# A change to a kernel

A Trainium2 kernel in raw Bass. Each change is traced through the code before it is run; then its result is given, and at the end why.

## The inputs

From the reference program:

~~~python
D_MODEL = 1024
BATCH = 1
SEQ = 512
DEPTH = 1
DEC_BATCH = 1
DEC_SEQ = 32
PAST_LEN = 256
CHUNK = 64
POOL_WIDTH = 512
POOL_GROUPS = 4
POOL_GROUP_DIM = POOL_WIDTH // POOL_GROUPS
POOL_WINDOWS = (2, 4, 8, 16)
POOL_STATE = max(POOL_WINDOWS) - 1
SB_HEADS = 8
SB_HEAD_DIM = 64
SB_WIDTH = SB_HEADS * SB_HEAD_DIM
Q_BLOCK = 128
D_FF = 4 * D_MODEL
PLE_DIM = 256
IN_WIDTH = POOL_WIDTH + 3 * SB_WIDTH + 2 * D_MODEL
EPS = 1e-6
kernel_name = "stickbreak_pool_hybrid_step"
_drawn_inputs = setup_inputs
def setup_inputs(seed: int = 0) -> dict:
    key = jax.random.key(seed)
    ks = jax.random.split(key, 24)
    f32 = jnp.float32
    def nrm(k, shape, scale):
        return jax.random.normal(k, shape, f32) * scale
    return {
        "x_prompt": nrm(ks[0], (BATCH, SEQ, D_MODEL), 1.0),
        "x_sample": nrm(ks[1], (DEC_BATCH, DEC_SEQ, D_MODEL), 1.0),
        "cache_k": nrm(ks[2], (DEPTH, DEC_BATCH, PAST_LEN, SB_HEADS, SB_HEAD_DIM), 1.0),
        "cache_v": nrm(ks[3], (DEPTH, DEC_BATCH, PAST_LEN, SB_HEADS, SB_HEAD_DIM), 1.0),
        "state_pool": nrm(ks[4], (DEPTH, DEC_BATCH, POOL_STATE, POOL_WIDTH), 1.0),
        "p_prompt": nrm(ks[5], (DEPTH, BATCH, SEQ, PLE_DIM), 1.0),
        "p_sample": nrm(ks[6], (DEPTH, DEC_BATCH, DEC_SEQ, PLE_DIM), 1.0),
        "g_mix": 1.0 + nrm(ks[7], (DEPTH, D_MODEL), 0.05),
        "w_in": nrm(ks[8], (DEPTH, D_MODEL, IN_WIDTH), D_MODEL ** -0.5),
        "b_gate": nrm(ks[9], (DEPTH, 2 * D_MODEL), 0.1),
        "w_pool_grp": nrm(ks[10], (DEPTH, POOL_GROUPS, POOL_GROUP_DIM, POOL_GROUP_DIM), POOL_GROUP_DIM ** -0.5),
        "pool_scale": 1.0 + nrm(ks[11], (DEPTH, POOL_WIDTH), 0.1),
        "w_pool_up": nrm(ks[12], (DEPTH, POOL_WIDTH, D_MODEL), POOL_WIDTH ** -0.5),
        "w_sb_up": nrm(ks[13], (DEPTH, SB_WIDTH, D_MODEL), SB_WIDTH ** -0.5),
        "w_out": nrm(ks[14], (DEPTH, D_MODEL, D_MODEL), D_MODEL ** -0.5),
        "g_mlp": 1.0 + nrm(ks[15], (DEPTH, D_MODEL), 0.05),
        "w_up": nrm(ks[16], (DEPTH, D_MODEL, D_FF), D_MODEL ** -0.5),
        "w_down": nrm(ks[17], (DEPTH, D_FF, D_MODEL), D_FF ** -0.5),
        "g_ple": 1.0 + nrm(ks[18], (DEPTH, D_MODEL), 0.05),
        "w_ple_gate": nrm(ks[19], (DEPTH, D_MODEL, D_MODEL), D_MODEL ** -0.5),
        "w_ple_proj": nrm(ks[20], (DEPTH, PLE_DIM, D_MODEL), PLE_DIM ** -0.5),
        "g_final": 1.0 + nrm(ks[21], (D_MODEL,), 0.05),
    }
def setup_inputs(seed=0):
    import zlib
    import numpy as np
    out = dict(_drawn_inputs(seed))
    spreads = {}
    factors = {'b_gate': 2.691, 'g_ple': 23.213}
    for name, (base, spread) in spreads.items():
        noise = np.random.default_rng([zlib.crc32(name.encode()), seed]).standard_normal(out[name].shape)
        drawn = base * np.exp(spread * noise) if base else spread * noise
        out[name] = __import__('jax').numpy.asarray(drawn.astype(out[name].dtype))
    for name, factor in factors.items():
        out[name] = (out[name] * factor).astype(out[name].dtype)
    return out
~~~

## The kernel

This version passes the check below. Parts that the changes do not touch are left out, as marked.

~~~python
from contextlib import ExitStack
import numpy as np
import concourse.bass as bass
from concourse import mybir
ALU = mybir.AluOpType
ACT = mybir.ActivationFunctionType
F32 = mybir.dt.float32
F32R = mybir.dt.float32r
P = 128
D_MODEL = 1024
SEQ = 512
DEC = 32
PAST = 256
TOK = SEQ + DEC
HALF = TOK // 2
HEADS = 8
DH = 64
PAIRS = HEADS * DH // P
# ... lines 19 to 21 left out
D_FF = 4 * D_MODEL
PLE = 256
EPS = 1e-6
KT = D_MODEL // P
QB = SEQ // P
S1_PER = 8
POOL_SQUARES = KT // 2
# ... lines 29 to 31 left out
CHUNKS = D_FF // D_MODEL
# ... lines 33 to 36 left out
W_RING = 4
RAW_RING = 2
AHEAD = W_RING - 1
N_GRP = T_MIX
N_VS = N_GRP + GROUPS + KT // 2
N_POOL = [N_GRP + GROUPS + m + (m >= KT // 2) for m in range(KT)]
N_ATT = N_GRP + GROUPS + KT + 1
# ... lines 44 to 49 stand in the diff
IN_X = (True, False, True, False, True, False, True)
OPENS = (True, True, False, False, False, True, False)
BY_ACT = (True, True, True, False, False, False, False)
UP_GROUPS = 2 * CHUNKS
LOADS = SIDES
ADDED = {"S1": ("A21", "A22"), "S2": ("A11", "S1"), "S3": ("A21", "A11"), "S4": ("A12", "S2")}
QUARTERS = ("A11", "A21", "A22", "A12")
RAW_BUFS = 10
def stage_results():
# ... lines 59 to 72 left out
    seq.append((("stat3",), 0, False))
# ... lines 74 to 95 left out
LOAD = {name: n for n, name in enumerate(STAGED_LOADS)}
# ... lines 97 to 99 left out
    return T_MLP + 16 * CHUNKS + 5 * (g - UP_GROUPS) + QUARTERS.index(what)
def stored_tile(name):
    if name[0] == "down":
        return T_MLP + 16 * name[1] + 8 + name[2]
    if name[0] == "proj":
# ... lines 105 to 110 stand in the diff
ZS = HEADS * DEC
PADW = STATE + SEQ + STATE + DEC
U_PROMPT = STATE
U_STATE = STATE + SEQ
U_SAMPLE = U_STATE + STATE
# ... lines 116 to 126 left out
def results_by(t):
# ... lines 128 to 137 left out
    if t < T_PLE:
        c, j = divmod(t - T_MLP, T_CHUNK)
        return NTH[("up", 2 * c + j // T_UP, j % T_UP) if j < 2 * T_UP else ("down", c, j - 2 * T_UP)] + 1
    g, j = divmod(t - T_PLE, T_UP + 1)
    return NTH[("ple", g, j) if j < T_UP else ("proj", KT // 2 * g + KT // 2 - 1)] + 1
STAGED = stage_results()
NTH = {name: N_OUT + i for i, (name, _, _) in enumerate(STAGED)}
# ... lines 145 to 151 left out
def hybrid_step_kernel(nc, w_tiles, x_t, p_t, ck_t, cv, state_t, w_grp, vecs,
                       y_t, k_t, v_t, pool_t):
    ctx = ExitStack()
    with ctx:
        def sb(name, shape, dt=F32):
            return ctx.enter_context(nc.sbuf_tensor(name, shape, dt))
        def sem(name):
            return ctx.enter_context(nc.semaphore(name))
        xt = sb("xt", [P, KT, TOK])
        rn = sb("rn", [P, TOK])
# ... lines 162 to 167 stand in the diff
        w_lo = sb("w_lo", [P, W_RING, KT, P], F32R)
        b_hi = sb("b_hi", [P, KT * TOK], F32R)
        b_base = nc.sbuf_base - KT * TOK * 4
# ... lines 171 to 177 stand in the diff
        def at(part, name, shape, dt=F32):
            t = nc.alloc_sbuf_tensor_at(name, shape, dt, offset=place[part])
            place[part] += 4 * int(np.prod(shape[1:]))
            return t
        a_hi = at(0, "a_hi", [P, KT * TOK], F32R)
        a_lo = at(0, "a_lo", [P, KT * TOK], F32R)
        gates = at(0, "gates", [P, 2 * KT, TOK])
        upad = at(1, "upad", [P, GROUPS, PADW])
        ysb = at(1, "ysb", [P, PAIRS, TOK])
        ckt = at(1, "ckt", [P, PAIRS, PAST])
        cvn = at(1, "cvn", [P, PAST // P, HEADS * DH])
        mean0 = [at(1, "mean0_hi", [P, TOK], F32R), at(1, "mean0_lo", [P, TOK], F32R)]
# ... lines 190 to 196 stand in the diff
        u_hi = at(0, "u_hi", [P, 7, KT // 2, HALF], F32R)
        u_lo = at(0, "u_lo", [P, 7, KT // 2, HALF], F32R)
        h_of = at(0, "h_of", [P, 2, 2, TOK])
        raw_more = at(1, "raw_more", [P, RAW_BUFS - RAW_RING, D_MODEL])
        assert place[0] == base + MIXER and place[1] <= base + MIXER + ATTEND
        h_two = nc.alloc_sbuf_tensor_at("h_two", [P, 2, 2, TOK], F32, offset=b_base + 4 * TOK * 4)
        psum = ctx.enter_context(nc.psum_tensor("psum", [P, 8, 512], F32))
        g_mix, g_mlp, g_ple, g_fin, bgate, pscale = (
# ... lines 205 to 210 left out
        def result(n):
            s = result_slot(n)
            return psum[:, 2 * s:2 * s + 2, 0:HALF]
        def pair_result(j, i):
            return result(j if isinstance(i, int) and i == 0 else S1_PER + j)
        flat = psum[:, 4:7, :].rearrange("p a c -> p (a c)")
        z_ps = flat[:, 0:Z_COLS]
        o_ps = psum[:, 7, :]
        zs_ps = psum[:, 4, :]
        zs2_ps = psum[0:DEC, 5, 0:ZS]
        os_ps = psum[:, 6, 0:ZS]
        QOF, KOF, VOF, SOF, GOF = 0, TOK, 2 * TOK, 2 * TOK + SEQ, KT * TOK - GROUPS * P
# ... lines 223 to 229 left out
        work_s2 = work[0:DEC, 2 * ZS:3 * ZS]
        vsn = work[0:DEC, 3 * ZS:3 * ZS + HEADS * DH]
        acc = work[:, 0:TOK]
        var = work[:, TOK:2 * TOK]
        parts = h_of[:, :, :, :].rearrange("p f n t -> p (f n t)").rearrange("p (s c) -> p s c", c=HALF)
# ... lines 235 to 240 left out
        def slot(n):
            return psum[:, 2 * slot_of(n):2 * slot_of(n) + 2, 0:HALF]
        def made(g, half, token_half):
            h = h_two if g == UP_GROUPS + 1 else h_of
            return h[:, half, :, token_half * HALF:(token_half + 1) * HALF]
# ... lines 246 to 251 stand in the diff
        vec_in = sem("vec_in")
        grp_in = sem("grp_in")
        past_in = sem("past_in")
        state_in = sem("state_in")
        half_in = [sem("half_in0"), sem("half_in1")]
# ... lines 257 to 271 left out
        full = sem("full")
# ... lines 273 to 277 left out
        sq_done = sem("sq_done")
# ... lines 279 to 281 left out
        log_done = sem("log_done")
        root_done = sem("root_done")
# ... lines 284 to 312 left out
        mix_done = sem("mix_done")
        bhi_done = sem("bhi_done")
        blo_done = sem("blo_done")
        res_done = sem("res_done")
        hhi_done = sem("hhi_done")
        hlo_done = sem("hlo_done")
# ... lines 319 to 325 stand in the diff
            b = raw_at(n)
            return 16 * ((n + RAW_RING) // RAW_BUFS + (T_MLP // RAW_RING - 1 + b if b < RAW_RING else 1))
        def sum_in(what):
            return {"S1": s1_in, "S2": s2_in, "S3": s3_in, "S4": s4_in}[what]
        def source(t):
# ... lines 331 to 349 left out
        def _(sp):
            first = (("w", 0), ("x", 0), ("x", 1), ("w", 1), ("x", 2), ("x", 3), ("x", 4), ("w", 2), ("x", 5),
                     ("x", 6), ("x", 7))
            for what, n in first:
                if what == "x":
                    sp.dma_start(xt[:, n, :], x_t[n, :, :]).then_inc(x_in[n], 16)
                elif n < 2:
                    part = slice(n * D_MODEL // 2, (n + 1) * D_MODEL // 2)
                    sp.dma_start(raw[:, 0, part], w_tiles[0, :, part]).then_inc(half_in[n], 16)
                else:
                    sp.dma_start(raw[:, 1, :], w_tiles[1, :, :]).then_inc(raw_in[1], 16)
            with sp.Fori(1, T_OUT // RAW_RING + 1) as r:
                for s in range(RAW_RING):
                    sp.wait_ge(wlo_done, r * RAW_RING + (s - RAW_RING + 1))
                    sp.dma_start(raw[:, s, :], w_tiles[r * RAW_RING + s, :, :]).then_inc(raw_in[s], 16)
            def wait_free(n):
                if n < RAW_BUFS - RAW_RING:
                    sp.wait_ge(yblo_done, 2)
                elif n < RAW_BUFS:
                    sp.wait_ge(wlo_done, T_MLP - RAW_RING + raw_at(n) + 1)
                else:
                    name = STAGED_LOADS[n - RAW_BUFS]
                    if name[0] == "down":
                        sp.wait_ge(wlo_done, t_down(name[1], name[2]) + 1)
                    elif name[0] == "p":
                        sp.wait_ge(ptlo_done, name[1] + 1)
                    elif name[0] == "proj":
                        sp.wait_ge(wlo_done, t_ple(name[1], T_UP) + 1)
                    else:
                        g, what = name
                        if what in ("S1", "S2"):
                            sp.wait_ge((s2_in if what == "S1" else s4_in)[g % 2], 16 * (g // 2 + 1))
                        sp.wait_ge(wlo_done, t_group(g, SIDES.index(what)) + 1)
            def staged(n):
                name = STAGED_LOADS[n]
                wait_free(n)
                if name[0] == "p":
                    sp.dma_start(raw_buf(n)[:, 0:TOK], p_t[:, name[1], :]).then_inc(raw_in[raw_at(n)], 16)
                else:
                    sp.dma_start(raw_buf(n), w_tiles[stored_tile(name), :, :]).then_inc(raw_in[raw_at(n)], 16)
            for j, t in enumerate(range(T_OUT + RAW_RING, T_MLP)):
                sp.wait_ge(wlo_done, t - RAW_RING + 1)
                sp.dma_start(raw[:, t % RAW_RING, :], w_tiles[t, :, :]).then_inc(raw_in[t % RAW_RING], 16)
                for n in range(2 * j, min(2 * j + 2, RAW_BUFS - RAW_RING)):
# ... lines 394 to 402 stand in the diff
            pool.memset(ident[:, :], 0.0).then_inc(base_made, 1)
            pool.memset(work[:, 0:P], -1.0).then_inc(base_made, 1)
            pool.memset(work[:, P:2 * P], -1.0).then_inc(base_made, 1)
            for n in range(STATE + 1):
                pool.memset(invc[:, n:n + 1], 1.0 / (n + 1)).then_inc(const_made, 1)
# ... lines 408 to 410 left out
            pool.affine_select(out=ident[:, :], in_=ident[:, :], compare_op=ALU.not_equal, fill=1.0,
# ... lines 412 to 414 left out
            pool.tensor_copy(negone[:, :], work[:, P:2 * P]).then_inc(const_made, 1)
            pool_own_count = [0]
            def link(ins):
                pool_own_count[0] += 1
                ins.then_inc(pool_own, 1)
                pool.wait_ge(pool_own, pool_own_count[0])
            pool.wait_ge(const_made, N_CONST)
            for k in range(POOL_SQUARES):
                x, e = xt[:, k, :], ev[:, 1 + k % 2, 0:TOK]
                pool.wait_ge(x_in[k], 16)
                if k == 0:
                    pool.tensor_tensor(acc, x, x, ALU.mult).then_inc(sq_added, 1)
                else:
                    link(pool.tensor_tensor(e, x, x, ALU.mult))
                    pool.wait_ge(sq_added, k)
                    pool.tensor_tensor(acc, acc, e, ALU.add).then_inc(sq_added, 1)
            def window_sums(g):
                pool.wait_ge(taken, 4 + g * S1_PER)
# ... lines 433 to 444 left out
            def window_mean(g, src):
# ... lines 446 to 449 left out
                link(pool.tensor_tensor(early, early, invc[:, 0:w], ALU.mult))
# ... lines 451 to 453 left out
            def mask_diagonals(done):
                for b in range(QB):
# ... lines 456 to 470 left out
            for ready, done in ((sp_done, spm_done), (prob_done, pm_done)):
                pool.wait_ge(ready, HEADS + 1)
                pool.affine_select(out=new, in_=new, compare_op=ALU.is_gt, fill=0.0,
                                   base=0, pattern=[[0, HEADS], [1, DEC]], channel_multiplier=-1).then_inc(done, 1)
            def second_part(g, what):
# ... lines 476 to 481 left out
                pool.wait_ge(raw_in[raw_at(n)], raw_count(n))
                pool.dma_start(raw_buf(n), src, accum_op=ALU.add).then_inc(sum_in(what)[g % 2], 16)
            for c in range(CHUNKS):
                for g, what in ((0, "S1"), (0, "S2"), (1, "S1"), (0, "S4"), (0, "S3"), (1, "S2"), (1, "S3"), (1, "S4")):
                    second_part(2 * c + g, what)
# ... lines 487 to 492 stand in the diff
            def split(t, i=0, per=0, left=None):
                if left is None:
                    left = results_by(t - W_RING)
                s = t % W_RING
                act.wait_ge(raw_in[t % RAW_RING], 16 * (t // RAW_RING + t % RAW_RING) + i * (16 * per // RAW_RING))
                if left is not None:
                    act.wait_ge(full, left + i * per)
                act.activation(w_hi[:, s, :, :].rearrange("p k c -> p (k c)"), raw[:, t % RAW_RING, :],
                               ACT.Copy).then_inc(whi_done, 1)
            def hi(t):
                src, landed = source(t)
                act.wait_ge(*landed)
                act.wait_ge(full, results_by(t - W_RING))
                act.activation(w_hi[:, t % W_RING, :, :].rearrange("p k c -> p (k c)"), src, ACT.Copy)\
# ... lines 507 to 512 left out
            def input_hi(k, g):
                act.activation(cols(a_hi, k), xt[:, k, :], ACT.Copy, scale=g[:, k:k + 1]).then_inc(xhi_done, 1)
            def square(k, n0, m=None):
                if k >= 2:
                    act.wait_ge(sq_added, n0 + k - 1)
                act.activation(ev[:, 1 + k % 2, 0:TOK], xt[:, k if m is None else m, :], ACT.Square)\
                   .then_inc(sq_done, 1)
            def root(nth):
                act.activation(ev[:, 1, 0:TOK], var, ACT.Ln).then_inc(log_done, 1)
                act.wait_ge(log_done, nth)
                act.activation(ev[:, 1, 0:TOK], ev[:, 1, 0:TOK], ACT.Exp, scale=-0.5).then_inc(root_done, 1)
            def tables(name):
                act.preload_act_table_set(name)
            def half(n, done):
                part = slice(n * D_MODEL // 2, (n + 1) * D_MODEL // 2)
                act.wait_ge(half_in[n], 16)
                act.activation(w_hi[:, 0, :, :].rearrange("p k c -> p (k c)")[:, part], raw[:, 0, part],
                               ACT.Copy).then_inc(done, 1)
# ... lines 531 to 540 left out
            act.dma_start(ev[:, 0, 0:GROUPS * P], w_grp).then_inc(grp_in, 16)
# ... lines 542 to 547 left out
            act.activation(b_hi[:, GOF:GOF + GROUPS * P], ev[:, 0, 0:GROUPS * P], ACT.Copy).then_inc(ghi_done, 1)
# ... lines 549 to 551 left out
            def chain(hh, i):
# ... lines 553 to 556 left out
                act.activation(work[:, :], work[:, :], ACT.Exp, scale=-1.0).then_inc(act_own, 1)
                act.wait_ge(act_own, 2 * g + 2)
                act.activation(work[:, :], work[:, :], ACT.Ln, bias=1.0).then_inc(ln_done, 1)
            def stick_hi(hh, i):
                g = 2 * i + hh
                act.wait_ge(spm_done, g * QB + QB)
                act.activation(b_hi[:, SOF:SOF + Z_COLS], work[:, :], ACT.Copy).then_inc(shi_done, 1)
            def prob(hh, i):
                g = 2 * i + hh
                act.wait_ge(c_done, g + 1)
                act.activation(work[:, :], z_ps, ACT.Exp).then_inc(prob_done, 1)
            def prob_hi(hh, i):
                g = 2 * i + hh
                act.wait_ge(pm_done, g * QB + QB)
                act.activation(b_hi[:, SOF:SOF + Z_COLS], work[:, :], ACT.Copy).then_inc(phi_done, 1)
            def mean_hi(g):
# ... lines 573 to 575 left out
                act.activation(out[:, SEQ:TOK], upad[:, g, U_SAMPLE:PADW], ACT.Copy).then_inc(mhi_done, 1)
# ... lines 577 to 579 left out
            def pair(i):
                first = isinstance(i, int) and i == 0
# ... lines 582 to 584 left out
                act.wait_ge(taken, 1 + i * S1_PER)
                act.activation(b_hi[:, QOF:QOF + TOK], ev[:, 0, 0:TOK], ACT.Copy).then_inc(qkhi_done, 1)
                split(AHEAD + 1, i, S1_PER, 1)
                act.wait_ge(taken, 2 + i * S1_PER)
                act.activation(b_hi[:, KOF:KOF + TOK], ev[:, 1, 0:TOK], ACT.Copy).then_inc(qkhi_done, 1)
                act.dma_start(k_t[i, :, :], ev[:, 1, 0:TOK]).then_inc(kv_out[0], 16)
# ... lines 591 to 598 left out
                act.wait_ge(taken, 3 + i * S1_PER)
                act.dma_start(v_t[i, :, :], ev[:, 2, 0:TOK]).then_inc(kv_out[1], 16)
                act.wait_ge(vt_done, i + 1)
                act.activation(b_hi[:, VOF:VOF + SEQ], o_ps, ACT.Copy).then_inc(vhi_done, 1)
# ... lines 603 to 627 left out
            def group_hi(g):
                act.wait_ge(full, N_GRP + g + 1)
                act.activation(halves(cols(a_hi, PAIRS + g)), result(N_GRP + g), ACT.Copy,
                               scale=pscale[:, g:g + 1]).then_inc(ghi_done, 1)
# ... lines 632 to 640 left out
            act.activation(av[:, :, 0:SEQ], ysb[:, :, 0:SEQ], ACT.Copy).then_inc(ybhi_done, 1)
# ... lines 642 to 646 left out
            act.activation(work_s, work_s, ACT.Exp, scale=-1.0).then_inc(act_own, 1)
            act.activation(work_s2, work_s2, ACT.Exp, scale=-1.0).then_inc(act_own, 1)
            act.wait_ge(act_own, 2 * HEADS + 4)
            act.activation(work_s, work_s, ACT.Ln, bias=1.0).then_inc(act_own, 1)
            act.activation(work_s2, work_s2, ACT.Ln, bias=1.0).then_inc(ln_done, 1)
            split(T_MIX + 3 + AHEAD)
            act.wait_ge(c_done, HEADS + 1)
            act.activation(work_s, zs_ps, ACT.Exp).then_inc(act_own, 1)
            act.activation(work_s2, zs2_ps, ACT.Exp).then_inc(prob_done, 1)
            tables(SIGMOID)
            act.wait_ge(y_done, HEADS + 2)
            act.activation(av[:, :, SEQ:TOK], ysb[:, :, SEQ:TOK], ACT.Copy).then_inc(ybhi_done, 1)
            act.wait_ge(taken, T_MIX)
            for m in range(KT):
                sigmoid(KT + m)
            for m in range(KT):
# ... lines 663 to 665 left out
                act.activation(cols(b_hi, m), gates[:, m, :], ACT.Copy).then_inc(bhi_done, 1)
# ... lines 667 to 691 left out
            act.wait_ge(full, N_OUT)
            act.wait_ge(blo_done, KT)
            ahead(T_OUT)
            for q in range(KT):
                act.wait_ge(taken, N_OUT + q + 1)
                operand_hi(0, q, g_mlp, T_OUT + q)
            def copy_quarter(g, n, s):
                act.wait_ge(full, n + 1)
                half, token_half = {"A11": (0, 0), "S1": (1, 1), "S2": (0, 1)}[SIDES[s]]
                act.activation(made(g, half, token_half), slot(n), ACT.Copy).then_inc(copied, 1)
            def half_made(g, half):
                if half == 0:
                    act.wait_ge(rel_done, 2 * g + 2)
                else:
                    n = NTH[("up" if g < UP_GROUPS else "ple", g % UP_GROUPS, SIDES.index("A22"))]
                    act.wait_ge(taken, taken_count(n))
# ... lines 708 to 713 left out
            def up_group(g):
                for s in range(T_UP):
# ... lines 716 to 727 left out
                    if g == 0 and s == 3:
                        act.wait_ge(taken, taken_count(NTH[("stat1",)]))
                        root(2)
            for c in range(CHUNKS):
# ... lines 732 to 738 left out
                else:
                    act.wait_ge(hlo_done, 2 * UP_GROUPS)
                    for q in range(KT):
                        act.wait_ge(taken, taken_count(NTH[("down", c, q)]))
                        operand_hi(1, q, g_ple, t_down(c, q))
            def embedding_hi(k):
                n = LOAD[("p", k)]
                act.wait_ge(raw_in[raw_at(n)], raw_count(n))
                act.activation(b_hi[:, k * TOK:(k + 1) * TOK], raw_buf(n)[:, 0:TOK], ACT.Copy).then_inc(pt_done, 1)
# ... lines 748 to 751 left out
            for g in range(2):
                for s in range(T_UP):
                    n = NTH[("ple", g, s)]
# ... lines 755 to 757 left out
                    if g == 0 and s == 3:
                        act.wait_ge(taken, taken_count(NTH[("stat2",)]))
                        root(3)
# ... lines 761 to 768 left out
                    if BY_ACT[s]:
                        copy_quarter(UP_GROUPS + g, n, s)
                ahead(t_ple(g, T_UP))
                gate_sigmoid(g, 1)
            tables(LOG_EXP)
            for q in range(KT // 2, KT):
# ... lines 775 to 782 stand in the diff
        @block.tensor
        def _(pe):
            def product(out, hi, lo, rhi, rlo, first, last, check=True):
                pe.matmul(out, hi, rhi, start=first, stop=False, skip_group_check=True)
                pe.matmul(out, hi, rlo, start=False, stop=False, skip_group_check=True)
                return pe.matmul(out, lo, rhi, start=False, stop=last, skip_group_check=True)
            def take(n, i=0, per=0):
                before = result_before(n) if isinstance(i, int) and i == 0 else n - 2
                if before is not None:
                    pe.wait_ge(taken, taken_by(before) + i * per)
            def dense(base, s, ks, acts, ready=None, weights_ready=None, opens=True, closes=True):
                for q, (k, wk) in enumerate(ks):
# ... lines 795 to 799 left out
                    for h in range(2):
                        pe.matmul(base[:, h, :], w_hi[:, s, wk, :], cols(hi, k, h * HALF, (h + 1) * HALF),
                                  start=(opens and q == 0), stop=False, skip_group_check=True)
                    for h in range(2):
                        pe.matmul(base[:, h, :], w_hi[:, s, wk, :], cols(lo, k, h * HALF, (h + 1) * HALF),
                                  start=False, stop=False, skip_group_check=True)
                    for h in range(2):
                        mm = pe.matmul(base[:, h, :], w_lo[:, s, wk, :],
                                       cols(hi, k, h * HALF, (h + 1) * HALF),
                                       start=False, stop=(closes and q == len(ks) - 1), skip_group_check=True)
                return mm
# ... lines 811 to 814 left out
            B = (b_hi, b_lo)
            def tile(j, i):
                weights(j, i, S1_PER)
                take(j, i, S1_PER)
                dense(pair_result(j, i), j % W_RING, ALL, A).then_inc(full, 1)
            def stats(n):
                out = psum[:, 6:8, 0:HALF] if n is None else result(n)
                for h in range(2):
                    mm = pe.matmul(out[:, h, :], negone[:, :].bitcast(F32), acc[:, h * HALF:(h + 1) * HALF],
                                   start=True, stop=True)
                return mm
            def scores(hh, i):
# ... lines 827 to 829 left out
                for b in range(QB):
# ... lines 831 to 833 left out
                    mm = product(z, b_hi[r, keys], b_lo[r, keys], b_hi[r, qs], b_lo[r, qs], b != 3, b != 1)
                mm.then_inc(z_done, 1)
            def sums(hh, i):
                g = 2 * i + hh
                pe.wait_ge(slo_done, g + 1)
                for b in range(QB):
                    for c in range(b, QB):
                        lhs = negtri if c == b else negone
                        z = z_ps[:, Z_OFF[b] + P * (c - b):Z_OFF[b] + Z_LEN[b]]
                        for part in (b_hi, b_lo):
                            mm = pe.matmul(z, lhs[:, :], part[:, SOF + Z_OFF[c]:SOF + Z_OFF[c] + Z_LEN[c]],
                                           start=False, stop=(c == QB - 1), skip_group_check=True)
                mm.then_inc(c_done, 1)
            def outputs(hh, i):
# ... lines 848 to 853 left out
                for b in range(QB):
                    vs = slice(VOF + P * b, VOF + P * (b + 1))
                    ps = slice(SOF + Z_OFF[b], SOF + Z_OFF[b] + Z_LEN[b])
                    mm = product(o_ps[:, P * b:SEQ], b_hi[:, vs], b_lo[:, vs], b_hi[:, ps], b_lo[:, ps],
                                 b == 0, b == QB - 1)
                mm.then_inc(o_done, 1)
            def v_rows(i):
                pe.wait_ge(taken, 3 + i * S1_PER)
                if not (isinstance(i, int) and i == 0):
                    pe.wait_ge(y_done, 2 * i)
                for b in range(QB):
                    mm = pe.transpose(o_ps[:, P * b:P * (b + 1)], ev[:, 2, P * b:P * (b + 1)], ident[:, :])
                mm.then_inc(vt_done, 1)
            def group(g):
# ... lines 868 to 874 left out
                for h in range(2):
                    c = slice(h * HALF, (h + 1) * HALF)
                    mm = product(result(n)[:, h, :], b_hi[:, wg], b_lo[:, wg], hi[:, c], lo[:, c], True, True)
                mm.then_inc(full, 1)
            def pool_part(m):
# ... lines 880 to 882 left out
                dense(result(n), t % W_RING, [(PAIRS + k, m % 2 * 4 + k) for k in range(4)], A,
                      (lambda k: (taken, N_GRP + 1 + k - PAIRS)) if m == 0 else None).then_inc(full, 1)
            def pair(i):
                first = isinstance(i, int) and i == 0
                if first:
                    dense(result(0), 0, ALL, A, lambda k: (xlo_done, k + 1),
                          lambda k: (half_lo_done, 1) if k < KT // 2 else (wlo_done, 1)).then_inc(full, 1)
# ... lines 890 to 899 left out
                if first:
                    pe.wait_ge(var_done, 1)
                    tile(3, i)
                    pe.wait_ge(taken, 4)
# ... lines 904 to 934 left out
            for p in range(PAIRS):
                mm = pe.matmul(zs2_ps[:, p * 2 * DEC:(p + 1) * 2 * DEC], kst[:, p, :], qbd[:, p, :],
                               start=(p == 0), stop=False, skip_group_check=True)
            mm.then_inc(z_done, 1)
            take(N_VS)
            for p in range(PAIRS):
                mm = pe.transpose(psum[0:DEC, 2 * result_slot(N_VS), P * p:P * (p + 1)], vst[:, p, :], ident[:, :])
            mm.then_inc(full, 1)
            pool_part(4)
            pool_part(5)
            pe.wait_ge(spm_done, HEADS * QB + 1)
# ... lines 946 to 952 left out
            pe.matmul(zs2_ps, tri[0:DEC, 0:DEC], work_s2, start=False, stop=True,
                      skip_group_check=True).then_inc(c_done, 1)
            pool_part(6)
            pe.wait_ge(pm_done, HEADS * QB + 1)
            pe.wait_ge(taken, N_VS + 1)
            for p in range(PAIRS):
# ... lines 959 to 963 left out
                mm = pe.matmul(o, vsn[:, P * p:P * (p + 1)], work_s2[:, q], start=False, stop=True,
                               skip_group_check=True)
            mm.then_inc(o_done, 1)
            pool_part(7)
            for m in range(KT):
# ... lines 969 to 973 left out
                dense(result(n), t % W_RING, [(k, m % 2 * 4 + k) for k in range(4)], A).then_inc(full, 1)
# ... lines 975 to 983 left out
            for q in range(KT):
# ... lines 985 to 987 left out
                dense(slot(n), t % W_RING, ALL, B,
                      (lambda k: (blo_done, k + 1)) if q == 0 else None).then_inc(full, 1)
            def product_of(t, n, s, made_by=None):
# ... lines 991 to 993 left out
                for k in range(KT // 2):
                    if made_by is not None:
                        pe.wait_ge(ulo_done, made_by + 3 * k + (1 if op in (B11, NT1) else 3 if op in (T3, T4) else 2))
                    for w_part, u_part in ((w_hi, u_hi), (w_hi, u_lo), (w_lo, u_hi)):
                        for two in range(2):
                            mm = pe.matmul(out[:, two, :], w_part[:, t % W_RING, 2 * k + two, :],
# ... lines 1000 to 1003 left out
            def statistics(name, n_squares):
                place_for(NTH[(name,)])
                pe.wait_ge(sq_added, n_squares)
                out = slot(NTH[(name,)])
                for h in range(2):
                    mm = pe.matmul(out[:, h, :], negone[:, :].bitcast(F32), acc[:, h * HALF:(h + 1) * HALF],
                                   start=True, stop=True)
                mm.then_inc(full, 1)
            def group_of(stage, g, tiles, made_by=None, stat=None, n_squares=0):
                for s in range(T_UP):
                    product_of(tiles + s, NTH[(stage, g, s)], s, made_by).then_inc(full, 1)
                    if s == 2 and stat:
                        statistics(stat, n_squares)
            def down(c):
                for ks, nth in (((0, 1), 1), ((4, 5), 2), ((2, 3), 3), ((6, 7), 4)):
                    for q in range(2):
# ... lines 1020 to 1023 left out
                        if q == 0:
                            pe.wait_ge(hlo_done, 4 * c + nth)
                        mm = dense(slot(n), t % W_RING, [(k, k) for k in ks], B, opens=(nth == 1), closes=(nth == 4))
                        if nth == 4:
                            mm.then_inc(full, 1)
                for q in range(2, KT):
                    t, n = t_down(c, q), NTH[("down", c, q)]
                    weights(t)
                    place_for(n)
                    dense(slot(n), t % W_RING, ALL, B).then_inc(full, 1)
            for c in range(CHUNKS):
                first = c == 0
                group_of("up", 2 * c, t_up(2 * c, 0), 0 if first else None, "stat1" if first else None, 2 * KT)
                group_of("up", 2 * c + 1, t_up(2 * c + 1, 0))
                down(c)
            def embedding(q):
                g = q // (KT // 2)
                t, n = t_ple(g, T_UP), NTH[("proj", q)]
# ... lines 1042 to 1046 left out
                for k in range(PLE // P):
                    wk = k * (KT // 2) + q % (KT // 2)
                    for h in range(2):
                        c = slice(k * TOK + h * HALF, k * TOK + (h + 1) * HALF)
                        mm = product(slot(n)[:, h, :], w_hi[:, t % W_RING, wk, :], w_lo[:, t % W_RING, wk, :],
                                     b_hi[:, c], b_lo[:, c], k == 0, k == PLE // P - 1)
                mm.then_inc(full, 1)
            for g in range(2):
                first = g == 0
                group_of("ple", g, t_ple(g, 0), 3 * KT // 2 if first else None, "stat2" if first else None, 3 * KT)
                for q in range(KT // 2):
                    embedding(KT // 2 * g + q)
            n = NTH[("stat3",)]
            place_for(n)
            for q in range(KT // 2 - 1, KT):
                m = PROJ_ORDER[q]
                if q < KT // 2:
                    pe.wait_ge(sq_added, 3 * KT + KT // 2)
# ... lines 1065 to 1074 stand in the diff
            def link(ins):
                own[0] += 1
                ins.then_inc(dve_own, 1)
                dve.wait_ge(dve_own, own[0])
            def split(t, i=0, per=0):
                s = t % W_RING
# ... lines 1081 to 1091 left out
            def input_lo(k, g, n0):
                dve.wait_ge(xhi_done, n0 + k + 1)
                dve.scalar_tensor_tensor(out=cols(a_lo, k), in0=xt[:, k, :], scalar=g[:, k:k + 1],
                                         in1=cols(a_hi, k), op0=ALU.mult, op1=ALU.subtract).then_inc(xlo_done, 1)
            def add_square(k, n0):
                dve.wait_ge(sq_done, n0 - POOL_SQUARES + k + 1)
                e = ev[:, 1 + k % 2, 0:TOK]
                if k == 0:
                    dve.tensor_copy(acc, e).then_inc(sq_added, 1)
                else:
                    dve.wait_ge(sq_added, n0 + k)
                    dve.tensor_tensor(acc, acc, e, ALU.add).then_inc(sq_added, 1)
            def inverse_rms(sums, nth, signal):
                variance(sums, signal)
                root_step(nth)
            def variance(sums, signal):
                dve.tensor_scalar(halves(var), sums, -1.0 / D_MODEL, EPS, ALU.mult, ALU.add).then_inc(signal, 1)
            def root_step(nth):
                dve.wait_ge(root_done, nth)
                r, t = ev[:, 1, 0:TOK], ev[:, 2, 0:TOK]
                link(dve.scalar_tensor_tensor(out=t, in0=r, scalar=-0.5, in1=r, op0=ALU.mult, op1=ALU.mult))
                link(dve.tensor_tensor(t, t, var, ALU.mult))
                link(dve.scalar_tensor_tensor(out=rn[:, :], in0=t, scalar=1.5, in1=r, op0=ALU.add, op1=ALU.mult))
            def normed(n, out, i=0, per=0, banks=None):
                dve.wait_ge(full, n + 1 + i * per)
# ... lines 1117 to 1141 left out
            def stick(hh, i):
                g = 2 * i + hh
                dve.wait_ge(ln_done, g + 1)
                dve.scalar_tensor_tensor(out=work[:, :], in0=z_ps, scalar=0.0, in1=work[:, :],
                                         op0=ALU.max, op1=ALU.add).then_inc(sp_done, 1)
# ... lines 1147 to 1158 left out
            def gate(jj, i):
                j = 4 + jj
                dve.wait_ge(full, j + 1 + i * S1_PER)
                dve.tensor_tensor(halves(gates[:, 4 * i + jj, :]), pair_result(j, i), halves(rn[:, :]), ALU.mult)\
                   .then_inc(taken, 1)
# ... lines 1164 to 1169 left out
            def group_lo(g):
                dve.wait_ge(ghi_done, g + 2)
                dve.scalar_tensor_tensor(out=halves(cols(a_lo, PAIRS + g)), in0=result(N_GRP + g),
                                         scalar=pscale[:, g:g + 1], in1=halves(cols(a_hi, PAIRS + g)),
                                         op0=ALU.mult, op1=ALU.subtract).then_inc(taken, 1)
            def pair(i):
                first = isinstance(i, int) and i == 0
# ... lines 1177 to 1180 left out
                dve.wait_ge(full, 1 + i * S1_PER)
                dve.scalar_tensor_tensor(out=halves(q), in0=pair_result(0, i), scalar=DH ** -0.5, in1=halves(rn[:, :]),
                                         op0=ALU.mult, op1=ALU.mult).then_inc(taken, 1)
                dve.wait_ge(taken, 1 + i * S1_PER)
# ... lines 1185 to 1193 left out
                normed(1, k, i, S1_PER, pair_result(1, i)).then_inc(taken, 1)
                dve.wait_ge(taken, 2 + i * S1_PER)
# ... lines 1196 to 1204 left out
                normed(2, v, i, S1_PER, pair_result(2, i)).then_inc(taken, 1)
                dve.wait_ge(taken, 3 + i * S1_PER)
# ... lines 1207 to 1211 left out
                dve.wait_ge(full, 4 + i * S1_PER)
# ... lines 1213 to 1216 left out
                dve.tensor_tensor(u[:, U_SAMPLE:PADW], pair_result(3, i)[:, 1, SEQ - HALF:HALF],
                                  rn[:, SEQ:TOK], ALU.mult).then_inc(taken, 1)
# ... lines 1219 to 1254 left out
            def heads_lo(nth, c):
                dve.wait_ge(ybhi_done, nth)
                dve.tensor_tensor(al[:, :, c], ysb[:, :, c], ah[:, :, c], ALU.subtract).then_inc(yblo_done, 1)
            def gated(n, g, nth):
                dve.wait_ge(sig_done, nth)
                dve.wait_ge(full, n + 1)
                dve.tensor_tensor(halves(gates[:, g, :]), result(n), halves(gates[:, g, :]), ALU.mult)\
                   .then_inc(taken, 1)
# ... lines 1263 to 1274 left out
            dve.wait_ge(full, N_VS + 1)
            dve.tensor_copy(vsn, psum[0:DEC, 2 * result_slot(N_VS), :]).then_inc(taken, 1)
            dve.wait_ge(ln_done, HEADS + 1)
            dve.scalar_tensor_tensor(out=work_s, in0=zs_ps, scalar=0.0, in1=work_s, op0=ALU.max, op1=ALU.add)
            dve.scalar_tensor_tensor(out=work_s2, in0=zs2_ps, scalar=0.0, in1=work_s2,
                                     op0=ALU.max, op1=ALU.add).then_inc(sp_done, 1)
# ... lines 1281 to 1284 left out
            for h in range(2):
                r = slice(DH * h, DH * (h + 1))
                o = os_ps.rearrange("p (k q) -> p k q", k=PAIRS)
                dve.tensor_copy(ysb[r, :, SEQ:TOK], o[r, :, DEC * h:DEC * (h + 1)]).then_inc(y_done, 1)
# ... lines 1289 to 1291 left out
            for m in range(KT):
# ... lines 1293 to 1295 left out
                dve.wait_ge(taken, N_ATT + m + 1)
# ... lines 1297 to 1301 left out
            def add_residual(n, m):
                dve.wait_ge(full, n + 1)
                dve.tensor_tensor(halves(xt[:, m, :]), slot(n), halves(xt[:, m, :]), ALU.add).then_inc(taken, 1)
            def operand_lo(nth, q, t):
                m, j = ORDER[q], ORDER[q] % 4
                of = 3 * (KT // 2 * nth + j)
                def low(first, last, at, made):
                    dve.wait_ge(uhi_done, made)
                    dve.tensor_tensor(u_lo[:, first:last + 1, j, :], parts[:, at:at + last - first + 1, :],
                                      u_hi[:, first:last + 1, j, :], ALU.subtract).then_inc(ulo_done, 1)
                if q < KT - 1:
                    ahead(t + 1)
                dve.wait_ge(xg_done, KT * nth + q + 1)
# ... lines 1315 to 1340 left out
            def add_quarter(g, n, s):
# ... lines 1342 to 1344 left out
                dve.wait_ge(copied, copied_count(NTH[(stage, g % UP_GROUPS, 2)]))
                dve.wait_ge(full, n + 1)
                dve.tensor_tensor(c, c, slot(n), ALU.add).then_inc(taken, 1)
            rn_of = [rn[:, i * HALF:(i + 1) * HALF].unsqueeze(1).broadcast_to([P, 2, HALF]) for i in range(2)]
            def scaled_first(g):
                stage = "up" if g < UP_GROUPS else "ple"
                dve.wait_ge(taken, taken_count(NTH[(stage, g % UP_GROUPS, SIDES.index("A12"))]))
                h = h_two if g == UP_GROUPS + 1 else h_of
                if g < UP_GROUPS:
                    dve.scalar_tensor_tensor(out=h[:, 0, :, :], in0=h[:, 0, :, :], scalar=0.0, in1=rn_twice,
                                             op0=ALU.max, op1=ALU.mult).then_inc(rel_done, 1)
                else:
                    dve.tensor_tensor(h[:, 0, :, :], h[:, 0, :, :], rn_twice, ALU.mult).then_inc(rel_done, 1)
            def scaled_second(g, side):
# ... lines 1359 to 1361 left out
                if side == "S3":
                    c, i = made(g, 1, 1), 1
                    dve.wait_ge(taken, taken_count(n))
                    dve.scalar_tensor_tensor(out=c, in0=c, scalar=relu[0], in1=rn_of[i],
                                             op0=relu[1], op1=ALU.mult).then_inc(rel_done, 1)
                else:
                    c, i = made(g, 1, 0), 0
                    dve.wait_ge(full, n + 1)
                    dve.scalar_tensor_tensor(out=c, in0=slot(n), scalar=relu[0], in1=rn_of[i],
                                             op0=relu[1], op1=ALU.mult).then_inc(taken, 1)
# ... lines 1372 to 1376 left out
            def statistics(name):
                dve.wait_ge(full, NTH[(name,)] + 1)
                variance(slot(NTH[(name,)]), taken)
# ... lines 1380 to 1398 left out
            for c in range(CHUNKS):
# ... lines 1400 to 1404 left out
                for q in range(KT):
                    if c < CHUNKS - 1:
                        if q:
                            ahead(t_down(c, q))
                        add_residual(NTH[("down", c, q)], ORDER[q])
                    else:
                        add_residual(NTH[("down", c, q)], ORDER[q])
# ... lines 1412 to 1416 left out
            def embedded(q):
                m, g, n = PROJ_ORDER[q], q // (KT // 2), NTH[("proj", q)]
                h = (h_two if g else h_of)[:, m // 4, m % 2, :]
                dve.wait_ge(psig_done, 2 * g + m // 4 + 1)
                dve.wait_ge(full, n + 1)
                dve.tensor_tensor(halves(h), slot(n), halves(h), ALU.mult).then_inc(taken, 1)
                dve.wait_ge(taken, taken_count(n))
                dve.tensor_tensor(xt[:, m, :], xt[:, m, :], h, ALU.add).then_inc(res_done, 1)
            for g in range(2):
                for s in range(T_UP):
                    ahead(t_ple(g, s))
                    if s == 3 and g == 0:
                        statistics("stat2")
# ... lines 1430 to 1433 left out
                    if SIDES[s] in ("S4", "S3", "A12"):
                        add_quarter(UP_GROUPS + g, NTH[("ple", g, s)], s)
                    if s == 3 and g == 0:
                        root_step(3)
                    if SIDES[s] == "S3":
                        scaled_second(UP_GROUPS + g, "S3")
                    if SIDES[s] == "A12":
                        scaled_first(UP_GROUPS + g)
                scaled_second(UP_GROUPS + g, "A22")
# ... lines 1443 to 1453 stand in the diff
           g_mix, w_in, b_gate, w_pool_grp, pool_scale, w_pool_up, w_sb_up, w_out,
           g_mlp, w_up, w_down, g_ple, w_ple_gate, w_ple_proj, g_final):
    import concourse.bacc as bacc
    from concourse.bass_utils import run_bass_kernel_spmd
    def rows(a):
# ... lines 1459 to 1481 left out
    def group_tiles(w, starts):
        quarters = {"A11": (0, 0), "A21": (1, 0), "A22": (1, 1), "A12": (0, 1)}
        out = []
        for what in QUARTERS:
            half, k_half = quarters[what]
            c = np.concatenate([w[:, a:a + P] for a in starts[half]], axis=1)[k_half * D_MODEL // 2:][:D_MODEL // 2]
# ... lines 1488 to 1512 left out
    ins = [nc.dram_tensor(n, a.shape, F32, kind="ExternalInput").ap() for n, a in arrays.items()]
# ... lines 1514 to 1523 left out
~~~

## The check

Each version is built for the chip and then run in the instruction-level simulator with its race detector on. The run must end, and the outputs must be finite and agree with the reference within bounds. A version can fail by a data race, a semaphore race, a deadlock, NaN or inf, wrong values, a read of memory that it has not written, or a refusal by the build. The simulator fills memory that was never written with NaN and refuses most reads of bytes that still belong to an earlier tile.

## Change 1, to the kernel above

~~~diff
--- before.py
+++ after.py
@@ -44,6 +44,7 @@
 N_OUT = N_ATT + KT
 ORDER = (0, 4, 1, 5, 2, 6, 3, 7)
 PROJ_ORDER = (0, 1, 4, 5, 2, 3, 6, 7)
+POOL_LAST = (0, 1)
 SIDES = ("A11", "S1", "S2", "S4", "S3", "A12", "A22")
 NT1, B11, B21, B22, NT2, T3, T4 = range(7)
 OPERAND = (B11, NT1, NT2, B22, T3, B21, T4)
@@ -105,6 +106,7 @@
         return T_MLP + 16 * CHUNKS + 5 * name[1] + 4
     g, what = name
     return quarter_tile(g, ADDED[what][0] if what in ADDED else what)
+BLOCKS = (0, P, 2 * P, 3 * P, TOK - P)
 Z_OFF = (0, 512, 1024, 896)
 Z_LEN = tuple(SEQ - P * b for b in range(QB))
 Z_COLS = sum(Z_LEN)
@@ -162,6 +164,7 @@
         ev = sb("ev", [P, 3, 576])
         work = sb("work", [P, Z_COLS])
         negone = sb("negone", [P, P], F32R)
+        ident = sb("ident", [P, P])
         vec = sb("vec", [P, 4 * KT + 2 * KT + GROUPS])
         invc = sb("invc", [P, STATE + 1])
         w_hi = sb("w_hi", [P, W_RING, KT, P], F32R)
@@ -171,7 +174,7 @@
         b_lo = sb("b_lo", [P, KT * TOK], F32R)
         raw = sb("raw", [P, RAW_RING, D_MODEL])
         MIXER, ATTEND = 4 * KT * TOK * 4, 4 * (GROUPS * PADW + PAIRS * TOK + 2 * PAIRS * PAST + 2 * TOK
-                                               + 2 * PAIRS * DEC + 2 * PAIRS * DEC + 2 * P)
+                                               + 2 * PAIRS * DEC + 2 * PAIRS * DEC + P)
         rest = ctx.enter_context(nc.sbuf_tensor("rest", [P, (MIXER + ATTEND) // 4], F32))
         base = nc.sbuf_base - (MIXER + ATTEND)
         place = [base, base + MIXER]
@@ -190,7 +193,6 @@
         qbd = at(1, "qbd", [P, PAIRS, 2 * DEC])
         kst = at(1, "kst", [P, PAIRS, DEC])
         vst = at(1, "vst", [P, PAIRS, DEC])
-        ident = at(1, "ident", [P, P])
         negtri = at(1, "negtri", [P, P], F32R)
         assert place == [base + MIXER, base + MIXER + ATTEND]
         place = [base, base + MIXER]
@@ -246,6 +248,8 @@
         def made_half(g, half):
             h = h_two if g == UP_GROUPS + 1 else h_of
             return h[:, half, :, :].rearrange("p n t -> p (n t)")
+        var_of_token, root_of_token, rn_of_token = (ev[:, 0, 8 * i:8 * i + len(BLOCKS)] for i in range(3))
+        rn_ps = [psum[:, 2 * i:2 * i + 2, :].rearrange("p a c -> p (a c)")[:, 0:TOK] for i in (1, 2)]
         rn_twice = rn[:, :].unsqueeze(1).broadcast_to([P, 2, TOK])
         taken = sem("taken")
         x_in = [sem(f"x_in{k}") for k in range(KT)]
@@ -319,7 +323,12 @@
         pt_done = sem("pt_done")
         ptlo_done = sem("ptlo_done")
         psig_done = sem("psig_done")
+        rn_done = sem("rn_done")
+        rn_spread = sem("rn_spread")
+        rn_copied = sem("rn_copied")
+        xg_last = sem("xg_last")
         fin_done = sem("fin_done")
+        fin_pool = sem("fin_pool")
         out_done = sem("out_done")
         pool_out = sem("pool_out")
         def raw_count(n):
@@ -394,9 +403,16 @@
                     staged(n)
             for n in range(RAW_BUFS - RAW_RING, len(STAGED_LOADS)):
                 staged(n)
+            by_dve = [m for m in range(KT) if m not in POOL_LAST]
             for k in range(KT):
-                sp.wait_ge(fin_done, k + 1)
-                sp.dma_start(y_t[k, :, :], xt[:, k, :]).then_inc(out_done, 16)
+                if k % 4 == 2:
+                    m = POOL_LAST[k // 4]
+                    sp.wait_ge(fin_pool, k // 4 + 1)
+                else:
+                    nth = k - (k + 1) // 4
+                    m = by_dve[nth]
+                    sp.wait_ge(fin_done, nth + 1)
+                sp.dma_start(y_t[m, :, :], xt[:, m, :]).then_inc(out_done, 16)
             sp.wait_ge(out_done, 16 * KT)
         @block.gpsimd
         def _(pool):
@@ -487,6 +503,10 @@
             for g in range(2):
                 for what in ("S1", "S2", "S3", "S4"):
                     second_part(UP_GROUPS + g, what)
+            pool.wait_ge(rn_copied, 1)
+            pool.wait_ge(xg_last, len(POOL_LAST))
+            for m in POOL_LAST:
+                pool.tensor_tensor(xt[:, m, :], xt[:, m, :], rn[:, :], ALU.mult).then_inc(fin_pool, 1)
         @block.scalar
         def _(act):
             act.dma_start(vec[:, :], vecs).then_inc(vec_in, 16)
@@ -775,8 +795,15 @@
                 m = PROJ_ORDER[q]
                 act.wait_ge(res_done, q + 1)
                 act.activation(h_two[:, m // 4, m % 2, :], xt[:, m, :], ACT.Square).then_inc(sq_done, 1)
+            for m in POOL_LAST:
+                act.wait_ge(sq_done, 4 * KT - POOL_SQUARES)
+                act.activation(xt[:, m, :], xt[:, m, :], ACT.Copy, scale=g_fin[:, m:m + 1]).then_inc(xg_last, 1)
             act.wait_ge(taken, taken_count(NTH[("stat3",)]))
-            root(4)
+            act.activation(root_of_token, var_of_token, ACT.Ln).then_inc(log_done, 1)
+            act.wait_ge(log_done, 4)
+            act.activation(root_of_token, root_of_token, ACT.Exp, scale=-0.5).then_inc(root_done, 1)
+            act.wait_ge(rn_spread, 2)
+            act.activation(rn[:, :], rn_ps[1], ACT.Copy).then_inc(rn_copied, 1)
             act.wait_ge(pool_out, 32)
             for s in kv_out:
                 act.wait_ge(s, 16 * PAIRS)
@@ -1065,10 +1092,17 @@
                 else:
                     pe.wait_ge(sq_done, 4 * KT - POOL_SQUARES - (KT - 1 - q))
                 squares = acc if q < KT // 2 else h_two[:, m // 4, m % 2, :]
-                for h in range(2):
-                    mm = pe.matmul(slot(n)[:, h, :], negone[:, :].bitcast(F32), squares[:, h * HALF:(h + 1) * HALF],
-                                   start=(q == KT // 2 - 1), stop=(q == KT - 1), skip_group_check=True)
+                for b, first in enumerate(BLOCKS):
+                    mm = pe.matmul(slot(n)[:, 0, b:b + 1], squares[:, first:first + P], negone[:, 0:1].bitcast(F32),
+                                   start=(q == KT // 2 - 1 and b == 0), stop=(q == KT - 1), skip_group_check=True)
             mm.then_inc(full, 1)
+            pe.wait_ge(rn_done, 1)
+            for spread in rn_ps:
+                for b, first in enumerate(BLOCKS):
+                    skip = b * P - first if b * P > first else 0
+                    mm = pe.matmul(spread[:, first + skip:first + P], rn_of_token[:, b:b + 1].broadcast_to([P, P]),
+                                   ident[:, skip:P], start=(b in (0, QB)), stop=True, skip_group_check=True)
+                mm.then_inc(rn_spread, 1)
         @block.vector
         def _(dve):
             own = [0]
@@ -1443,11 +1477,20 @@
                 ahead(t_ple(g, T_UP))
                 for q in range(KT // 2):
                     embedded(KT // 2 * g + q)
-            statistics("stat3")
-            root_step(4)
+            n = NTH[("stat3",)]
+            dve.wait_ge(full, n + 1)
+            dve.tensor_scalar(var_of_token, slot(n)[:, 0, 0:len(BLOCKS)], -1.0 / D_MODEL, EPS, ALU.mult, ALU.add)\
+               .then_inc(taken, 1)
+            dve.wait_ge(root_done, 4)
+            t, r = rn_of_token, root_of_token
+            link(dve.scalar_tensor_tensor(out=t, in0=r, scalar=-0.5, in1=r, op0=ALU.mult, op1=ALU.mult))
+            link(dve.tensor_tensor(t, t, var_of_token, ALU.mult))
+            dve.scalar_tensor_tensor(out=t, in0=t, scalar=1.5, in1=r, op0=ALU.add, op1=ALU.mult).then_inc(rn_done, 1)
+            dve.wait_ge(rn_spread, 1)
             for m in range(KT):
-                dve.scalar_tensor_tensor(out=xt[:, m, :], in0=xt[:, m, :], scalar=g_fin[:, m:m + 1],
-                                         in1=rn[:, :], op0=ALU.mult, op1=ALU.mult).then_inc(fin_done, 1)
+                if m not in POOL_LAST:
+                    dve.scalar_tensor_tensor(out=xt[:, m, :], in0=xt[:, m, :], scalar=g_fin[:, m:m + 1],
+                                             in1=rn_ps[0], op0=ALU.mult, op1=ALU.mult).then_inc(fin_done, 1)
 _SHAPES = [("y_t", (KT, P, TOK)), ("k_t", (PAIRS, P, TOK)), ("v_t", (PAIRS, P, TOK)),
            ("pool_t", (2, P, GROUPS, STATE))]
 def kernel(x_prompt, x_sample, cache_k, cache_v, state_pool, p_prompt, p_sample,
~~~

### Trace

1. The hunks in order.
- `POOL_LAST = (0, 1)` names two final tiles for gpsimd. `BLOCKS` is (0, 128, 256, 384, 416).
- `ident` moves from the overlaid part 1 to its own `sb`; ATTEND loses P columns.
- Three 5-column views of `ev[:, 0]` and two PSUM views `rn_ps` (banks 2-3 and 4-5) are added.
- Five semaphores are added: `rn_done`, `rn_spread`, `rn_copied`, `xg_last`, `fin_pool`.
- SP stores the tiles in a new order. Pool gains two multiplies.
- ACT gains two in-place scales of `xt`, roots on 5 columns, and a copy into `rn`.
- PE's stat3 becomes 1-column matmuls, and a spread of `rn` is added.
- DVE takes six final tiles and reads `rn_ps[0]`.

2. Space. `ident` adds 128 × 4 = 512 bytes, and `rest` shrinks by 512, so the total is unchanged. Part 1 now holds upad 4·574 = 2296, ysb 2176, ckt and cvn 2048, the means 1088, qbd 256, kst 128, vst 128 and negtri 128, which is 8248 words. ATTEND is 2296 + 2176 + 2048 + 1088 + 256 + 256 + 128 = 8248, so the first assertion holds. `raw_more` needs 8·1024 = 8192 words, which is at most 8248, so the second holds. `b_base` is taken right after `b_hi` and `base` right after `rest`, so neither is shifted wrongly.

3. Is `ident` still intact at the end? Before the change it lay where `raw_more` later lands. Now it has its own bytes, and the printed writers are only the memset and the `affine_select` at the start. The earlier transposes already read it on PE, so the late read finds the identity.

4. stat3 by hand. q runs 3..7. At q=3 the stationary operand is `acc[:, first:first+128]` and the moving one is `negone[:, 0:1]` viewed as F32. The output is [128 tokens, 1] at column b, the negated sum of squares. `start` is set only at q=3, b=0. The Trainium skill's PSUM page says this clears the bits of the whole bank over the written quadrants, so b=1..4 at q=3 find clear bits and overwrite, while q=4..7 add. A `start` at every b of q=3 would also have worked, since nothing has accumulated yet. At q=7 the columns hold the full sums. Stationary blocks end at 128, 256, 384, 512 and 544, within TOK. Both operands are fp32, since `acc` and `h_two` are F32.

5. DVE variance. `full >= n+1` precedes a read of `slot(n)[:, 0, 0:5]`, five written columns. The result is sums · (-1/1024) + EPS, and it increments `taken` once, as `variance(..., taken)` did. ACT's wait for `taken_count(NTH[("stat3",)])` keeps its number.

6. Roots. The old `root(4)` waited for `log_done` 4 and incremented `root_done` to 4; the new lines do one increment each, so the counts match. Ln reads `var_of_token` (columns 0..4), writes `root_of_token` (8..12), then Exp runs in place after its wait. `rn_of_token` is columns 16..20. The views are disjoint. DVE waits for `root_done` 4, links twice, and the last step `(t + 1.5) * r` increments `rn_done`. That is the same Newton step as `root_step`.

7. Could another user of `ev[:, 0]` be in flight? Printed users are the mixer's q operand and the group weights, long finished. `root` and the squares use `ev[:, 1]` and `ev[:, 2]`. Left-out lines may use it; nothing printed does at this stage.

8. Spread by hand. `rn_ps[0]` is banks 2-3 flattened, columns 0..543; the second is banks 4-5. For b=0..3 skip is 0 and the outputs are columns 0..127 up to 384..511, all in the first bank. For b=4, `b * P` = 512 exceeds 416, so skip = 96, the output is columns 512..543 in the next bank, and the moving operand is `ident[:, 96:128]`, 32 columns. out[m, j] = Σ_k rn[k]·ident[k, 96+j] = rn of token 416+96+j = 512+j. `start` is true at b=0 and b=4, the first write in each bank; b=1..3 overwrite clear bits. No output crosses a bank. The stationary operand is a step-0 broadcast of a [P,1] column within one partition; the Trainium skill states no rule against a repeated free-dimension read, and dim 0 still steps one row.

9. Do the spread's writes collide with older PSUM readers? PE waits for `rn_done`, which DVE posts after all its `embedded` reads and the stat3 read, on a strict FIFO queue with linked waits. ACT's older PSUM reads precede its `root_done` 4 increment, on which DVE waited. So whichever slot stat3 has, including 1 or 2, banks 2-5 are quiet.

10. Overlap after `rn_spread` 1. DVE reads banks 2-3 while PE writes banks 4-5; ACT waits for 2 before reading banks 4-5. The Trainium skill says matmuls complete in program order and that collisions need the same bank, so an increment on the last matmul of each spread covers its five. Only PE increments `rn_spread`. Each final DVE instruction has one PSUM tensor input, which is legal.

11. ACT's write of `rn`. Are earlier readers of `rn` done? DVE read it through `rn_twice` and `rn_of` before `rn_done`, and ACT writes after `rn_spread` 2, which follows. The new DVE tail no longer reads `rn`.

12. In-place scale of `xt[:, 0]` and `xt[:, 1]`. The last ACT loop waits for `res_done` up to 8, so every `embedded` write of `xt` has landed, tiles 0 and 1 (q = 0, 1) included. Then `sq_done >= 28` is awaited: 4·8 − 4 = 28 matches PE's last wait at q=7, so all ACT squares of `xt` are finished. PE reads `acc` and `h_two`, not `xt`. DVE's tail skips tiles 0 and 1. Square and Copy need no special table; the Trainium skill lists copy as filler in every set.

13. Pool. It waits for `rn_copied` 1 and `xg_last` 2, then multiplies two distinct SBUF tiles by `rn`. No PSUM operand appears, and the two instructions do not depend on one another, so the warning about Pool cores does not bite. The product is x·g·rn, as on DVE.

14. SP's order: k=0 → nth 0, tile 2; k=1 → 1, tile 3; k=2 → Pool tile 0, `fin_pool` 1; k=3 → 2, tile 4; k=4 → 3, tile 5; k=5 → 4, tile 6; k=6 → tile 1, `fin_pool` 2; k=7 → 7−2 = 5, tile 7. Each tile is stored once after its own increment, and `out_done` reaches 128.

15. Cycle check. ACT squares → PE stat3 → DVE variance → ACT root → DVE Newton → PE spread → DVE, ACT → Pool → SP. ACT's new scales come before its stat3 wait and depend on nothing later. Pool's earlier queue serves loads already consumed. There is no cycle. The reused Python names `first`, `n`, `t`, `r` come after their earlier loops, and the nested functions printed take their own.

16. Weighing: no fault is found in the printed lines. The riskiest access is PE's write of banks 2-5, closed by `pe.wait_ge(rn_done, 1)`; next is ACT's in-place write of `xt`, closed by the `res_done` waits. Residual doubt lies in left-out users of `ev[:, 0]` and in the builder's acceptance of the broadcast stationary operand. The forecast is a pass.

Verdict before the run: it passes the check (chance of passing: 88 in 100).

### Result

The version passed the check. It also gave the right result on a Trainium2 chip.

## Why change 1 passed

A near version failed with a data race:

~~~text
PsumBankConflict: PSUM bank conflict (core 0): Activation READ(psum) and the earlier DVE READ(psum) both use PSUM bank 2, partitions 0-31, and nothing orders them: the earlier instruction is DVE instruction #549 and engine Activation is only synchronized with DVE instructions through #543.
[cut]
~~~

From that version to this one:

~~~diff
--- before.py
+++ after.py
@@ -250,5 +250,5 @@
             return h[:, half, :, :].rearrange("p n t -> p (n t)")
         var_of_token, root_of_token, rn_of_token = (ev[:, 0, 8 * i:8 * i + len(BLOCKS)] for i in range(3))
-        rn_ps = psum[:, 2:4, :].rearrange("p a c -> p (a c)")[:, 0:TOK]
+        rn_ps = [psum[:, 2 * i:2 * i + 2, :].rearrange("p a c -> p (a c)")[:, 0:TOK] for i in (1, 2)]
         rn_twice = rn[:, :].unsqueeze(1).broadcast_to([P, 2, TOK])
         taken = sem("taken")
@@ -803,6 +803,6 @@
             act.wait_ge(log_done, 4)
             act.activation(root_of_token, root_of_token, ACT.Exp, scale=-0.5).then_inc(root_done, 1)
-            act.wait_ge(rn_spread, 1)
-            act.activation(rn[:, :], rn_ps, ACT.Copy).then_inc(rn_copied, 1)
+            act.wait_ge(rn_spread, 2)
+            act.activation(rn[:, :], rn_ps[1], ACT.Copy).then_inc(rn_copied, 1)
             act.wait_ge(pool_out, 32)
             for s in kv_out:
@@ -1098,9 +1098,10 @@
             mm.then_inc(full, 1)
             pe.wait_ge(rn_done, 1)
-            for b, first in enumerate(BLOCKS):
-                skip = b * P - first if b * P > first else 0
-                mm = pe.matmul(rn_ps[:, first + skip:first + P], rn_of_token[:, b:b + 1].broadcast_to([P, P]),
-                               ident[:, skip:P], start=(b in (0, QB)), stop=True, skip_group_check=True)
-            mm.then_inc(rn_spread, 1)
+            for spread in rn_ps:
+                for b, first in enumerate(BLOCKS):
+                    skip = b * P - first if b * P > first else 0
+                    mm = pe.matmul(spread[:, first + skip:first + P], rn_of_token[:, b:b + 1].broadcast_to([P, P]),
+                                   ident[:, skip:P], start=(b in (0, QB)), stop=True, skip_group_check=True)
+                mm.then_inc(rn_spread, 1)
         @block.vector
         def _(dve):
@@ -1490,5 +1491,5 @@
                 if m not in POOL_LAST:
                     dve.scalar_tensor_tensor(out=xt[:, m, :], in0=xt[:, m, :], scalar=g_fin[:, m:m + 1],
-                                             in1=rn_ps, op0=ALU.mult, op1=ALU.mult).then_inc(fin_done, 1)
+                                             in1=rn_ps[0], op0=ALU.mult, op1=ALU.mult).then_inc(fin_done, 1)
 _SHAPES = [("y_t", (KT, P, TOK)), ("k_t", (PAIRS, P, TOK)), ("v_t", (PAIRS, P, TOK)),
            ("pool_t", (2, P, GROUPS, STATE))]
~~~

The easiest place to break is the end, where two engines read the spread `rn` from PSUM together. DVE starts its six final multiplies after `dve.wait_ge(rn_spread, 1)`, and ACT starts its copy into `rn` after `act.wait_ge(rn_spread, 2)`; nothing orders those two readers. They stay apart by bank: `for i in (1, 2)` gives DVE `rn_ps[0]` in banks 2-3 and ACT `rn_ps[1]` in banks 4-5, and PE writes both copies in `for spread in rn_ps`.

The near version had one `rn_ps = psum[:, 2:4, :]`, and both engines waited for `rn_spread` 1. Its message reports an ACT read and an unordered earlier DVE read, #549, in bank 2, partitions 0-31. The pair is likely ACT's `act.activation(rn[:, :], rn_ps, ACT.Copy)` and a DVE final multiply with `in1=rn_ps`.

The deciding rule is in the message and in the Trainium skill's PSUM page: two engines may not access one bank and quadrant at once, reads against reads included.

The second copy also leaves PE writing banks 4-5 while DVE reads 2-3, again different banks. The increment on each copy's last matmul covers its five, since matmuls complete in program order.

The trace in hindsight. Step 10 decided it: it put DVE in banks 2-3 and ACT in banks 4-5 and tested the overlap.

Step 4 is false where it says "A start at every b of q=3 would also have worked". The start at b=4 would clear the bank's bits again, so q=4 would overwrite columns 0..3 and lose the `acc` sums there. Only column 4 would keep them. The code's `b == 0` avoids this.

Steps 7 and 9 leaned partly on left-out lines. The pass settles, for the simulator and the run on the chip, the doubts about `ev[:, 0]` and the broadcast stationary operand.

To carry over. When a change lets two engines read one PSUM result, check that they are ordered or read copies in different banks, because two unordered reads of one bank and quadrant can already collide.
